# A change to a kernel

A Trainium2 kernel in raw Bass. Each change is traced through the code before it is run; then its result is given, and at the end why.

## The inputs

From the reference program:

~~~python
D_MODEL = 1024
BATCH = 1
SEQ = 512
DEPTH = 1
DEC_BATCH = 8
DEC_SEQ = 8
PAST_LEN = 2048
PAGE_SIZE = 128
ROPE_THETA = 500000.0
EPS = 1e-6
H_A = 8
HKV_A = 2
DH_A = 64
ROT_A = DH_A // 4
H_IDX = 4
D_IDX = 64
ROT_IDX = D_IDX // 4
TOPK_MAX = 256
H_B = 8
DN_B = 64
DR_B = 32
DV_B = 64
D_CQ = 384
D_C = 256
PEER_HEADS = 8
N_KEYS = 128
N_EXPERTS = N_KEYS * N_KEYS
D_KEY = 128
PEER_TOPK = 16
Q_BLOCK = 128
PEER_BLOCK = 128
IN_WIDTHS = (H_A * DH_A, HKV_A * DH_A, HKV_A * DH_A, H_IDX * D_IDX, D_IDX, H_IDX, D_CQ, D_C, DR_B)
IN_OFFSETS = tuple(sum(IN_WIDTHS[:i + 1]) for i in range(len(IN_WIDTHS) - 1))
D_IN = sum(IN_WIDTHS)
D_MIX = H_A * DH_A + H_B * DV_B
kernel_name = "hymba_dsa_mla_peer_step"
_drawn_inputs = setup_inputs
def setup_inputs(seed: int = 0) -> dict:
    key = jax.random.key(seed)
    ks = jax.random.split(key, 32)
    f32 = jnp.float32
    n_pages = PAST_LEN // PAGE_SIZE
    n_used = DEC_BATCH * n_pages
    n_phys = n_used + max(1, n_used // 4)
    def nrm(k, shape, scale=1.0):
        return jax.random.normal(k, shape, f32) * scale
    def gain(k, d):
        return 1.0 + 0.05 * jax.random.normal(k, (d,), f32)
    page_table = jax.random.permutation(ks[7], n_phys)[:n_used].reshape(DEC_BATCH, n_pages).astype(jnp.int32)
    return {
        'x_prompt': nrm(ks[0], (BATCH, SEQ, D_MODEL)),
        'x_sample': nrm(ks[1], (DEC_BATCH, DEC_SEQ, D_MODEL)),
        'cache_a_k': nrm(ks[2], (n_phys, PAGE_SIZE, HKV_A, DH_A)),
        'cache_a_v': nrm(ks[3], (n_phys, PAGE_SIZE, HKV_A, DH_A)),
        'cache_a_kidx': nrm(ks[4], (n_phys, PAGE_SIZE, D_IDX)),
        'cache_b_ckv': nrm(ks[5], (n_phys, PAGE_SIZE, D_C)),
        'cache_b_kpe': nrm(ks[6], (n_phys, PAGE_SIZE, DR_B)),
        'page_table': page_table,
        'g_norm_mix': gain(ks[8], D_MODEL),
        'w_in': nrm(ks[9], (D_MODEL, D_IN), D_MODEL ** -0.5),
        'g_q_a': gain(ks[10], DH_A),
        'g_k_a': gain(ks[11], DH_A),
        'g_k_idx': gain(ks[12], D_IDX),
        'g_cq': gain(ks[13], D_CQ),
        'w_uq': nrm(ks[14], (D_CQ, H_B * (DN_B + DR_B)), D_CQ ** -0.5),
        'g_ckv': gain(ks[15], D_C),
        'w_uk': nrm(ks[16], (D_C, H_B * DN_B), D_C ** -0.5),
        'w_uv': nrm(ks[17], (D_C, H_B * DV_B), D_C ** -0.5),
        'g_q_b': gain(ks[18], DN_B + DR_B),
        'g_k_b': gain(ks[19], DN_B + DR_B),
        'w_out': nrm(ks[20], (D_MIX, D_MODEL), D_MIX ** -0.5),
        'g_norm_ffn': gain(ks[21], D_MODEL),
        'w_peer_q': nrm(ks[22], (D_MODEL, PEER_HEADS * D_KEY), D_MODEL ** -0.5),
        'peer_sub_keys': nrm(ks[23], (PEER_HEADS, 2, N_KEYS, D_KEY // 2), (D_KEY // 2) ** -0.5),
        'peer_u': nrm(ks[24], (N_EXPERTS, D_MODEL), D_MODEL ** -0.5),
        'peer_v': nrm(ks[25], (N_EXPERTS, D_MODEL), PEER_HEADS ** -0.5),
    }
def setup_inputs(seed=0):
    import zlib
    import numpy as np
    out = dict(_drawn_inputs(seed))
    spreads = {}
    factors = {'g_q_a': 3.614, 'g_cq': 3.957, 'g_q_b': 4.176, 'g_k_b': 3.906}
    for name, (base, spread) in spreads.items():
        noise = np.random.default_rng([zlib.crc32(name.encode()), seed]).standard_normal(out[name].shape)
        drawn = base * np.exp(spread * noise) if base else spread * noise
        out[name] = __import__('jax').numpy.asarray(drawn.astype(out[name].dtype))
    for name, factor in factors.items():
        out[name] = (out[name] * factor).astype(out[name].dtype)
    return out
~~~

## The kernel

This version passes the check below. Parts that the changes do not touch are left out, as marked.

~~~python
from contextlib import ExitStack
import concourse.bass as bass
from concourse import mybir
F32 = mybir.dt.float32
I32 = mybir.dt.int32
BF16 = mybir.dt.bfloat16
U32 = mybir.dt.uint32
ALU = mybir.AluOpType
ACT = mybir.ActivationFunctionType
AX = mybir.AxisListType.X
ds = bass.ds
P = 128
D = 1024
SEQ = 512
NB, NT = 8, 8
NTOK = NB * NT
# ... lines 17 to 21 left out
HI, DI = 4, 64
HB, DN, DR, DV = 8, 64, 32, 64
DQK = DN + DR
DCQ, DC = 384, 256
# ... lines 26 to 29 left out
KD = D // P
NTILE = SEQ // P + 1
# ... lines 32 to 42 left out
def program(nc, a, o):
    ctx = ExitStack()
    with ctx:
        def sb(name, shape, dt=F32):
            return ctx.enter_context(nc.sbuf_tensor(name, shape, dt))
        def sem(name):
            return ctx.enter_context(nc.semaphore(name))
        ident = sb("ident", [P, P])
# ... lines 51 to 53 left out
        rope_a = tables[:, SEQ + 384:SEQ + 384 + 16 * NTILE].rearrange("p (s t k) -> p s t k", s=2, t=NTILE)
        rope_b = tables[:, SEQ + 384 + 16 * NTILE:].rearrange("p (s t k) -> p s t k", s=2, t=NTILE)
        g_cols = sb("g_cols", [P, KD + DCQ // P])
# ... lines 57 to 61 left out
        stat = sb("stat", [P, 64])
        xall = sb("xall", [P, NTILE, D])
# ... lines 64 to 96 left out
        w_uq = work.view(DCQ // P, HB * DQK)
        cur = work.view(DIN)
        xn = work.view(D)
        xT = work.view(2, KD, P)
        cqT = work.view(DCQ // P, P)
# ... lines 102 to 104 left out
        cur_sq = [work.view(HA + KVA, DH), work.view(DI), vb[:, NTILE - 1, 0:DCQ], work.view(DC)]
        up_sq = cur[:, 0:2 * HB * DQK]
        ki2 = work.view(2 * DI)
# ... lines 108 to 112 left out
        HBUF_AT = SIZE - 2 * D
        ATT_END = KEPT_END + 11108
        att = Region(KEPT_END, ATT_END)
        s_cur = att.view(2, SEQ)
        P_CUR_AT = att.at
        p_cur = att.view(2, SEQ)
        pT = att.view(2, SEQ)
        o_blk = att.view(2, KD, P)
        assert KTOP_P == P and KTOP_S == 8 * 32
        sel = att.view(3, SEQ)
# ... lines 123 to 125 left out
        early = Region(OT_AT, OT_AT + 4 * D)
        relus = [None, Region(P_CUR_AT, P_CUR_AT + 2 * SEQ).view(HI, 2 * P), early.view(HI, 3 * P), early.view(HI, 4 * P)]
        hbuf = Region(HBUF_AT, HBUF_AT + D).view(D)
        ukT = Region(HBUF_AT, HBUF_AT + D).view(4, DC)
        sk = Region(HBUF_AT + D, SIZE).view(PH * 2, DK // 2)
        after = Region(ATT_END, HBUF_AT)
        g_ffn = after.view(D)
# ... lines 133 to 143 left out
        w_out = after.view(KD, D)
        X_END = 7816
        EXTRA = 6
        ring = [Region(X_END + r * D, KEPT_END).view(D) for r in range(EXTRA)]
        ring.append(tables[:, 0:D])
        ring.append(Region(HBUF_AT + D, SIZE).view(D))
        ring += [Region(W_OUT_PLACE + c * D, W_OUT_PLACE + KD * D).view(D) for c in range(KD)]
# ... lines 151 to 172 left out
        mixer = Region(X_END + EXTRA * D, KEPT_END)
# ... lines 174 to 211 left out
        w_q0 = [X.view(D), X.view(D), ring[0], ring[1], ring[2], ring[EXTRA + 1]]
# ... lines 213 to 221 left out
        h_now = ctx.enter_context(nc.psum_tensor("h_now", [P, D], F32))
        ps = [ctx.enter_context(nc.psum_tensor(f"ps{i}", [P, 512], F32)) if i not in (1, 4) else h_now[:, 512 * (i // 4):512 * (i // 4) + 512] for i in range(8)]
        ident_in = sem("ident_in")
        g_mix_in = sem("g_mix_in")
        const_in = sem("const_in")
        w_in_in = [sem(f"w_in_in{i}") for i in range(4)]
        x0_in = sem("x0_in")
        x_in = sem("x_in")
        weights_in = sem("weights_in")
        x_sum = sem("x_sum")
# ... lines 232 to 238 stand in the diff
        cur_mean = sem("cur_mean")
        cur_root = sem("cur_root")
        cur_normed = sem("cur_normed")
        cur_turned = sem("cur_turned")
        latents_ready = sem("latents_ready")
        up_done = sem("up_done")
        up_ready = sem("up_ready")
        up_mean = sem("up_mean")
        up_root = sem("up_root")
        up_normed = sem("up_normed")
        up_turned = sem("up_turned")
        tile_kept = sem("tile_kept")
        rows_out = sem("rows_out")
        rows_left = sem("rows_left")
        S = {n: sem(n) for n in (
# ... lines 254 to 263 left out
        landed = [sem(f"landed{r}") for r in range(NRING)]
# ... lines 265 to 287 left out
        SHARES = [(38, 54, 3, 4), (100, 160, 2, 3), (167, 184, 1, 2), (258, 275, 1, 2), (362, 480, 3, 5), (480, 496, 1, 2), (SEQ, STEPS, 1, 2)]
        def on_dve(m):
            k = m + LAG
            for k0, k1, part, whole in SHARES:
                if k0 <= k < k1:
                    return m < SEQ and m * part % whole < part
# ... lines 294 to 372 left out
        def unit(n):
# ... lines 374 to 378 left out
            g, c = i // 2, i % 2
            r = slice(64 * c, 64 * c + 64)
# ... lines 381 to 393 stand in the diff
            sp.dma_start(ones[:], a["c_ones"]).then_inc(const_in, 16)
            sp.dma_start(new_keys[:], a["c_new_keys"]).then_inc(const_in, 16)
# ... lines 396 to 398 left out
            def row(name, n):
                return a[name].rearrange("(o d) -> o d", o=1).broadcast_to([P, n])
            sp.dma_start(g_kidx[:], row("g_k_idx", DI)).then_inc(const_in, 16)
            sp.dma_start(g_ckv[:], row("g_ckv", DC)).then_inc(const_in, 16)
            sp.dma_start(g_qk[:, 0, :], row("g_q_b", DQK)).then_inc(const_in, 16)
# ... lines 404 to 409 stand in the diff
                    out = o[f"{dst}_{name}"]
                    rows = out[t * P:(t + 1) * P, :] if dst == "p" else out
# ... lines 412 to 417 stand in the diff
                sp.sem_inc(rows_left, 1)
            sp.wait_ge(cur_normed, NTILE)
# ... lines 420 to 422 left out
            def load_w_out(dst, c0, w, s):
                for k in range(KVA):
                    rows = a["w_out"][k * G * DH:(k + 1) * G * DH, c0:c0 + w].rearrange("(g d) n -> d g n", g=G)
                    sp.dma_start(dst[k * DH:(k + 1) * DH, 0:G, :], rows).then_inc(s, 16)
                sp.dma_start(dst[:, G:, :], a["w_out"][HA * DH:, c0:c0 + w].rearrange("(c p) n -> p c n", p=P)).then_inc(s, 16)
            def load_w_q0(c, s):
                sp.dma_start(w_q0[c % 6][:], a["w_peer_q"][c * P:(c + 1) * P, :]).then_inc(s, 16)
            sp.wait_ge(proj_done, 4 * NTILE)
            sp.dma_start(g_ffn[:], row("g_norm_ffn", D)).then_inc(S["g_ffn_in"], 16)
# ... lines 432 to 434 left out
            load_w_out(w_out, 0, D, S["w_out_in"])
# ... lines 436 to 477 left out
            def y_store(t):
# ... lines 479 to 481 left out
                dst = o["p_y"][t * P:(t + 1) * P, :] if t < NTILE - 1 else o["s_y"]
                sp.dma_start(dst, xall[0:P if t < NTILE - 1 else NTOK, t, :]).then_inc(S["y_out"], 16)
# ... lines 484 to 497 left out
        def _(pool):
            for c in range(KD):
                pool.dma_start(w_in[:, c, :], a["w_in"][c * P:(c + 1) * P, :]).then_inc(w_in_in[c // 2], 16)
# ... lines 501 to 567 left out
        def _(act):
            sc = nc.scalar.activation
            def x_square(t):
                sc(xn[:], xall[:, t, :], ACT.Square, accum_out=stat[:, 0:1]).then_inc(x_sum, 1)
# ... lines 572 to 590 stand in the diff
                for i in range(2):
                    sc(qbT[:, 4 * i:4 * i + 4, cols], ps[i][0:DQK, :].rearrange("p (g k) -> p g k", g=4), ACT.Copy)
                    last = sc(kbT[:, 4 * i:4 * i + 4, cols], ps[6 + i][0:DQK, :].rearrange("p (g k) -> p g k", g=4), ACT.Copy)
# ... lines 594 to 598 left out
                act.wait_ge(up_mean, t + 1)
                sc(stat[:, 32:48], stat[:, 32:48], ACT.Sqrt).then_inc(up_root, 1)
# ... lines 601 to 612 stand in the diff
                sc(ckvT[:], ps[6][:, 0:2 * P].rearrange("p (c k) -> p c k", c=2), ACT.Copy)
                sc(qaT[:, :, cols], ps[0][:].rearrange("p (g k) -> p g k", g=G), ACT.Copy)
# ... lines 615 to 620 left out
                qb2 = qb[:].rearrange("p h d -> p (h d)")
                sc(qb2[:, 0:512], ps[0][:], ACT.Copy)
# ... lines 623 to 630 stand in the diff
            def keep_latents_s():
                act.wait_ge(cur_turned, NTILE)
                for c in range(3):
                    sc(cqT[:, c, :], ps[6][:, c * P:c * P + P], ACT.Copy, scale=g_cols[:, KD + c:KD + c + 1])
# ... lines 635 to 637 left out
            def keep_up_s():
# ... lines 639 to 642 left out
                sc(qiT[:, :, S_COLS], ps[6][:, 256:512].rearrange("p (g k) -> p g k", g=2), ACT.Copy).then_inc(up_ready, 1)
# ... lines 644 to 646 left out
                    last = sc(qbT[:, 4 * i:4 * i + 4, S_COLS], ps[6 + i][0:DQK, :].rearrange("p (g k) -> p g k", g=4), ACT.Copy)
                last.then_inc(tile_kept, 1)
# ... lines 649 to 662 stand in the diff
            def keep_index(i):
                for h in range(HI):
# ... lines 665 to 706 left out
            def norm(t, junk):
                hold(act, S["mixed"], 2 * t + 2)
                sc(junk, xall[:, t, :], ACT.Square, accum_out=stat[:, 40:41]).then_inc(x_sum, 1)
# ... lines 710 to 734 left out
            for n in range(NU):
                blk, kind, nk, q, keys, values, chunk, col, scale = unit(n)
                act.wait_ge(S["biased"], n + 1)
                hold(act, S["p_turned"], n - 1)
                sc(p_cur[:, n % 2, 0:nk], s_cur[:, n % 2, 0:nk], ACT.Exp, scale=scale, bias=stat[:, 2 + n % 2:3 + n % 2],
# ... lines 740 to 804 left out
            def mixer_b(b):
# ... lines 806 to 830 left out
                sc(s_s[:], s_s[:], ACT.Exp, scale=DQK ** -0.5).then_inc(S["b_exped"], 1)
# ... lines 832 to 849 left out
            def index_rows():
                for q in range(5):
                    yield
                    act.wait_ge(S["i_rows"], q + 1)
                    src = ps[3 + 2 * (q % 2)][0:NTOK, :]
                    if q < 4:
                        in_order = i_row[0:NTOK, 0:PAST].rearrange("t (p j) -> t j p", j=PART)
                        sc(in_order[:, 4 * q:4 * q + 4, :], src.rearrange("t (j p) -> t j p", j=4), ACT.Copy).then_inc(S["i_kept"], 1)
                    else:
                        sc(i_row[0:NTOK, PAST:PAST + NT], src[:, 0:NT], ACT.Copy).then_inc(S["i_kept"], 1)
# ... lines 860 to 879 left out
            def mixer_a(b):
# ... lines 881 to 897 left out
                sc(sa_s[:], sa_s[:], ACT.Exp, scale=DH ** -0.5).then_inc(S["a_exped"], 1)
# ... lines 899 to 906 left out
            def latent():
# ... lines 908 to 913 left out
                act.drain()
# ... lines 915 to 927 left out
            for k in range(STEPS):
# ... lines 929 to 934 left out
                if 0 <= m < NCOLS:
# ... lines 936 to 939 left out
                    if not on_dve(m):
                        act.wait_ge(landed[r], landing["v", t, n])
                        sc(ring[r][:], ring[r][:], ACT.Copy, scale=wts[:, t % 2, n:n + 1]).then_inc(S["v_scaled"], 1)
# ... lines 943 to 947 left out
        def _(dve):
            v = nc.vector
            def settle():
                dve.drain()
            def rope(x, n, half, tab, t):
                shape = [P, n, half]
                cos = tab[:, 0, t:t + 1, :].broadcast_to(shape)
                sin = tab[:, 1, t:t + 1, :].broadcast_to(shape)
                x1, x2 = x[:, :, 0:half], x[:, :, half:2 * half]
                tmp = [rt[:, i, 0:n * half].rearrange("p (n k) -> p n k", n=n) for i in range(4)]
# ... lines 958 to 964 left out
                settle()
            def x_norm(t):
# ... lines 967 to 975 stand in the diff
                for sq, (c0, w) in zip(cur_sq, at_cols):
                    x = cur[:, c0:c0 + w]
# ... lines 978 to 986 left out
                v.tensor_scalar(stat[:, 27:28], stat[:, 27:28], 1.0 / DCQ, EPS, ALU.mult, ALU.add)
                v.tensor_scalar(stat[:, 28:29], stat[:, 28:29], 1.0 / DC, EPS, ALU.mult, ALU.add).then_inc(cur_mean, 1)
                dve.wait_ge(cur_root, t + 1)
                v.reciprocal(stat[:, 16:29], stat[:, 16:29])
                settle()
                heads = cur[:, 0:640].rearrange("p (h d) -> p h d", d=DH)
                v.tensor_tensor(heads, heads, stat[:, 16:26].unsqueeze(2).broadcast_to([P, 10, DH]), ALU.mult)
                v.tensor_scalar(cur[:, OCQ:OCQ + DCQ], cur[:, OCQ:OCQ + DCQ], stat[:, 27:28], None, ALU.mult)
# ... lines 995 to 998 left out
                v.tensor_tensor(heads[:, 0:HA], heads[:, 0:HA], g_heads[:, 0:1, :].broadcast_to([P, HA, DH]), ALU.mult)
                v.tensor_tensor(heads[:, HA:], heads[:, HA:], g_heads[:, 1:2, :].broadcast_to([P, KVA, DH]), ALU.mult)
# ... lines 1001 to 1003 left out
                rope(cur[:, OKPE:OKPE + DR].unsqueeze(1), 1, 16, rope_b, t)
                last = v.tensor_copy(ki2[:].rearrange("p (a d) -> p a d", a=2), cur[:, OKI:OKI + DI].unsqueeze(1).broadcast_to([P, 2, DI]))
                if t < NTILE - 1:
                    dve.wait_ge(tile_kept, t + 1)
                    last = v.tensor_copy(kb[:, :, DN:DQK], cur[:, OKPE:OKPE + DR].unsqueeze(1).broadcast_to([P, HB, DR]))
                last.then_inc(cur_normed, 1)
            def norm_up(t):
                dve.wait_ge(up_ready, t + 1)
# ... lines 1012 to 1022 left out
                v.reciprocal(stat[:, 32:32 + n], stat[:, 32:32 + n])
                settle()
                for i, x in reversed(list(enumerate(both))):
# ... lines 1026 to 1040 stand in the diff
            seen = [causal[:, 384 - i * P:384 - i * P + (i + 1) * P] for i in range(4)]
            def sum_index(i):
                dve.wait_ge(S["idx_relu"], HI * i)
# ... lines 1044 to 1048 left out
            def diagonals():
                for h in range(HI):
                    last = v.tensor_scalar(w_diag[0:NTOK, h, :], ident[0:NTOK, 0:NTOK], wi[0:NTOK, 4, h:h + 1], (HI * DI) ** -0.5, ALU.mult, ALU.mult)
                last.then_inc(S["w_diag"], 1)
            sum_index(1)
            def mix_add(t, banks):
                for j, bank in enumerate(banks):
                    dve.wait_ge(S["o_up"], 2 * t + 2 if t < 2 else 4 + KD)
                    x1 = xall[:, t, 512 * j:512 * j + 512]
                    v.tensor_tensor(x1, x1, ps[bank][:], ALU.add).then_inc(S["mixed"], 1)
            def norm(t):
                yield
                dve.wait_ge(x_sum, NTILE + t + 1)
                v.tensor_scalar(stat[:, 41:42], stat[:, 40:41], 1.0 / D, EPS, ALU.mult, ALU.add).then_inc(x_mean, 1)
# ... lines 1063 to 1065 left out
                v.reciprocal(stat[:, 43:44], stat[:, 42:43])
                settle()
                v.scalar_tensor_tensor(hbuf[:], xall[:, t, :], stat[:, 43:44], g_ffn[:], ALU.mult, ALU.mult).then_inc(S["h_row"], 1)
# ... lines 1069 to 1072 left out
            def out(n):
                blk, kind, nk, q, keys, values, chunk, col, scale = unit(n)
# ... lines 1075 to 1078 left out
            def invert(n):
                dve.wait_ge(S["exped"], n + 1)
                v.reciprocal(stat[:, 6 + n % 2:7 + n % 2], stat[:, 4 + n % 2:5 + n % 2])
# ... lines 1082 to 1085 left out
            def choose_experts(t, h0=0, h1=PH):
# ... lines 1087 to 1091 left out
                def top16(values, indices, scores, n):
                    half = n // 2
                    for x in range(n):
                        v.max(values(x)[:, 0:8], scores(x))
                        if x == half - 1:
# ... lines 1097 to 1099 left out
                    for x in range(n):
                        v.max_index(indices(x)[:, 0:8], values(x)[:, 0:8], scores(x))
                        if x == half - 1:
# ... lines 1103 to 1105 left out
                    for x in range(n):
                        v.match_replace(scores(x), values(x)[:, 0:8], scores(x), TAKEN)
                        if x == half - 1:
# ... lines 1109 to 1111 left out
                    for x in range(n):
                        v.max(values(x)[:, 8:16], scores(x))
                        if x == half - 1:
# ... lines 1115 to 1117 left out
                    for x in range(n):
                        v.max_index(indices(x)[:, 8:16], values(x)[:, 8:16], scores(x))
                        if x == half - 1:
# ... lines 1121 to 1125 left out
                for i0, i1, w, at in ((0, 4, TK, 0), (4, TK, 4, 4 * TK)):
                    n = i1 - i0
                    v.tensor_tensor(cand[:, h0:h1, at:at + n * w].rearrange("p h (i j) -> p h i j", i=n), sv[:, h0:h1, 0, i0:i1].unsqueeze(3).broadcast_to([P, heads, n, w]),
                                    sv[:, h0:h1, 1, 0:w].unsqueeze(2).broadcast_to([P, heads, n, w]), ALU.add)
# ... lines 1130 to 1152 left out
                for half in range(2):
                    place = cib[:, half, h0:h1].rearrange("p h k -> p (h k)").unsqueeze(2).broadcast_to([P, heads * TK, TK])
                    v.tensor_tensor(hot[:, h0 * TK:h1 * TK], place, iota16_b.unsqueeze(1).broadcast_to([P, heads * TK, TK]), ALU.is_equal)
# ... lines 1156 to 1158 left out
                    v.tensor_tensor(hot4, hot4, sif[:, h0:h1, half, :].unsqueeze(2).broadcast_to([P, heads, TK, TK]), ALU.mult)
                    settle()
                    yield
                    v.tensor_reduce(esel[:, half, h0:h1], hot4, AX, ALU.add)
# ... lines 1163 to 1166 left out
                v.tensor_tensor(cv[:, h0:h1], cv[:, h0:h1], m_gate[:, h0:h1].unsqueeze(2).broadcast_to([P, heads, TK]), ALU.subtract).then_inc(S["f_centered"], 1)
                yield
                v.scalar_tensor_tensor(experts[:, t, h0 * TK:h1 * TK].unsqueeze(1), esel[:, 0:1, h0:h1].rearrange("p a h k -> p a (h k)"), float(NK),
# ... lines 1170 to 1177 left out
                v.reciprocal(m_gate[:, h0:h1], m_gate[:, h0:h1])
                settle()
                v.tensor_tensor(gates[:, t, h0 * TK:h1 * TK].rearrange("p (h k) -> p h k", h=heads), cv[:, h0:h1], m_gate[:, h0:h1].unsqueeze(2).broadcast_to([P, heads, TK]), ALU.mult)
# ... lines 1181 to 1183 left out
            for n in range(NU):
                blk, kind, nk, q, keys, values, chunk, col, scale = unit(n)
# ... lines 1186 to 1190 left out
                v.tensor_scalar(stat[:, 2 + n % 2:3 + n % 2], stat[:, n % 2:n % 2 + 1], -scale, None, ALU.mult).then_inc(S["biased"], 1)
# ... lines 1192 to 1235 left out
            def mixer_b(b):
# ... lines 1237 to 1273 left out
                v.tensor_scalar(m_diag[0:NTOK, :], ident[0:NTOK, 0:NTOK], stat[0:NTOK, 20:21], None, ALU.mult).then_inc(S["bm_diag"], 1)
# ... lines 1275 to 1277 left out
                v.tensor_tensor(s_s[:], s_s[:], ps[2][:, P:P + NTOK].unsqueeze(1).broadcast_to([P, NPG + 1, NTOK]), ALU.subtract).then_inc(S["b_centered"], 1)
# ... lines 1279 to 1291 left out
            def index():
# ... lines 1293 to 1295 left out
                for b in range(NB):
# ... lines 1297 to 1301 left out
                    v.scalar_tensor_tensor(w_relu[:, NPG:, :], ps[5][:, 0:HI * NT].unsqueeze(1), 0.0, w, ALU.max, ALU.mult).then_inc(S["i_evac"], 1)
# ... lines 1303 to 1421 left out
            def mixer_a(b):
                for j in range(12):
                    for i, (g0, g1) in enumerate(((0, 8), (8, 16), (16, 17))):
                        if j == (5, 9, 11)[i]:
                            n = g1 - g0
                            dve.wait_ge(S["a_scored"], 3 * b + i + 1)
                            m = sel_s[:, g0:g1, b * NT:(b + 1) * NT].unsqueeze(2).broadcast_to([P, n, HA, NT])
# ... lines 1429 to 1438 left out
                v.tensor_scalar(a_diag[0:NTOK, :], ident[0:NTOK, 0:NTOK], stat[0:NTOK, 22:23], None, ALU.mult).then_inc(S["am_diag"], 1)
# ... lines 1440 to 1442 left out
                v.tensor_tensor(sa_s[:], sa_s[:], ps[5][:, 0:NTOK].unsqueeze(1).broadcast_to([P, NPG + 1, NTOK]), ALU.subtract).then_inc(S["a_centered"], 1)
# ... lines 1444 to 1450 left out
                v.reciprocal(stat[0:NTOK, 23:24], ps[3][0:NTOK, P:P + 1])
# ... lines 1452 to 1456 left out
            def mix_sample():
# ... lines 1458 to 1460 left out
                for j, bank in enumerate((3, 5)):
                    x1 = xall[:, NTILE - 1, 512 * j:512 * j + 512]
                    v.tensor_tensor(x1, x1, ps[bank][:], ALU.add).then_inc(S["mixed"], 1)
                yield
            def y_add(t):
# ... lines 1466 to 1468 left out
                for j, bank in enumerate((3, 5)):
                    n = P if t < NTILE - 1 else NTOK
                    x1 = xall[0:n, t, 512 * j:512 * j + 512]
# ... lines 1472 to 1482 left out
            for k in range(STEPS):
# ... lines 1484 to 1499 left out
                if 0 <= m < NCOLS and on_dve(m):
# ... lines 1501 to 1504 left out
                    v.scalar_tensor_tensor(xall[:, t, :], ring[r][:], wts[:, t % 2, n:n + 1], xall[:, t, :], ALU.mult, ALU.add).then_inc(S["v_mixed"], 1)
# ... lines 1506 to 1514 left out
            v.tensor_tensor(accT[:, :, 0:NTOK], accT[:, :, 0:NTOK], accT[:, :, NTOK:2 * NTOK], ALU.add).then_inc(S["accT_s"], 1)
            all_of(y_add(NTILE - 1))
# ... lines 1517 to 1530 stand in the diff
                for c in range(k0, k1):
                    last = te.matmul(ps[2 + i][:, 0:w], xT[:, t % 2, c, :], w_in[:, c, c0:c0 + w], start=(c == 0), stop=(c == KD - 1))
                if k1 == KD:
                    last.then_inc(proj_done, 1)
            def turn_cur(t):
                pe.wait_ge(cur_normed, t + 1)
                pe.wait_ge(tile_kept, t + 1)
                for g in range(G):
                    te.transpose(ps[0][:, g * P:(g + 1) * P], cur[:, g * P:(g + 1) * P], ident[:])
                te.transpose(ps[1][:, 0:P], cur[:, OKA:OKA + P], ident[:])
                for c in range(3):
                    te.transpose(ps[1][:, (c + 1) * P:(c + 2) * P], cur[:, OCQ + c * P:OCQ + (c + 1) * P], ident[:])
                for c in range(2):
                    te.transpose(ps[6][:, c * P:(c + 1) * P], cur[:, OCKV + c * P:OCKV + (c + 1) * P], ident[:])
                te.transpose(ps[6][:, 2 * P:3 * P], ki2[:], ident[:])
                for c in range(2):
                    last = te.transpose(ps[7][:, c * P:(c + 1) * P], cur[:, OQI + c * P:OQI + (c + 1) * P], ident[:])
                last.then_inc(cur_turned, 1)
            def up(t):
# ... lines 1550 to 1555 left out
                    te.matmul(ps[6][:], ckvT[:, c, :], w_uk[:, c, :], start=(c == 0), stop=(c == 1))
                for c in range(2):
                    last = te.matmul(ps[7][:], ckvT[:, c, :], w_uv[:, c, :], start=(c == 0), stop=(c == 1))
# ... lines 1559 to 1566 stand in the diff
                    last = te.transpose(ps[6 + h // 4][0:DQK, (h % 4) * P:(h % 4 + 1) * P], kb[:, h, :], ident[:])
                last.then_inc(up_turned, 1)
            def project(t):
                pe.wait_ge(xT_ready, t + 2)
                project_group(t + 1, 0)
                if t:
                    turn_qk(t - 1)
                project_group(t + 1, 1)
                turn_cur(t)
# ... lines 1576 to 1584 stand in the diff
                pe.wait_ge(tile_kept, NTILE)
                for c in range(3):
                    te.transpose(ps[6][:, c * P:(c + 1) * P], cur[:, OCQ + c * P:OCQ + (c + 1) * P], ident[:])
                te.transpose(ps[6][:, 3 * P:], ki2[:], ident[:])
                for g in range(G):
                    last = te.transpose(ps[7][:, g * P:(g + 1) * P], cur[:, g * P:(g + 1) * P], ident[:])
                last.then_inc(cur_turned, 1)
            def up_s():
# ... lines 1593 to 1597 left out
                for c in range(2):
                    last = te.transpose(ps[6][:, 256 + c * P:256 + (c + 1) * P], cur[:, OQI + c * P:OQI + (c + 1) * P], ident[:])
                last.then_inc(up_done, 1)
            def turn_q_s():
                pe.wait_ge(up_normed, NTILE)
# ... lines 1603 to 1609 stand in the diff
                for i, (c0, w) in enumerate(group_cols(DIN)):
# ... lines 1611 to 1619 stand in the diff
                for h in range(HI):
                    if i == 1:
                        pe.wait_ge(cur_ready, 4 * (NTILE - 1) + h + 1)
# ... lines 1623 to 1630 left out
            def prepare():
# ... lines 1632 to 1638 left out
                for i in range(2):
                    hold(pe, S["qabs_ready"], i)
                    for h in range(4):
                        for c in range(2):
                            last = te.transpose(ps[6 + h // 2][0:DN, (h % 2) * DC + c * P:(h % 2) * DC + (c + 1) * P], w_uk[:, c, (4 * i + h) * DN:(4 * i + h + 1) * DN], ident[:])
# ... lines 1644 to 1656 left out
                for h in range(PH):
                    last = te.transpose(ps[6 + h // 4][:, (h % 4) * P:(h % 4 + 1) * P], sk[:, 2 * h:2 * h + 2, :].rearrange("p a d -> p (a d)"), ident[:])
                last.then_inc(S["sk_turned"], 1)
            def score(n):
                blk, kind, nk, q, keys, values, chunk, col, scale = unit(n)
                te.matmul(ps[n % 2][:, 0:nk], q, keys, start=True, stop=True).then_inc(S["scored"], 1)
            def attend(n):
                blk, kind, nk, q, keys, values, chunk, col, scale = unit(n)
# ... lines 1665 to 1669 left out
            def turn_o(blk):
# ... lines 1671 to 1678 left out
                for c in range(KD):
                    last = te.transpose(ps[6 + c // 4][:, (c % 4) * P:(c % 4 + 1) * P], o_blk[:, blk % 2, c, :], ident[:])
# ... lines 1681 to 1697 left out
            def score_keys(j, bank):
                for x in range(4):
                    h, half = 4 * (j // 2) + x, j % 2
                    r = slice(64 * half, 64 * half + 64)
                    last = te.matmul(ps[bank][:, x * P:(x + 1) * P], qpT[r, h, :], skT[r, h, :], start=True, stop=True)
                last.then_inc(S["routed"], 1)
            def first_route():
                pe.wait_ge(S["h_row"], 1)
                pe.wait_ge(S["oT_ready"], 3)
                for c in range(KD):
                    last = te.transpose(ps[6 + c // 4][:, (c % 4) * P:(c % 4 + 1) * P], hbuf[:, c * P:(c + 1) * P], ident[:])
# ... lines 1709 to 1735 left out
            for n in range(NU):
# ... lines 1737 to 1739 left out
                for k in range(blk + 1):
                    last = te.transpose(ps[2 + n % 2][:, k * P:(k + 1) * P], p_cur[:, n % 2, k * P:(k + 1) * P], ident[:])
# ... lines 1742 to 1762 left out
            def route(t, packed=False):
# ... lines 1764 to 1766 left out
                for c in range(KD):
                    last = te.transpose(ps[3 + 2 * (c // 4)][:, (c % 4) * P:(c % 4 + 1) * P], hbuf[:, c * P:(c + 1) * P], ident[:])
# ... lines 1769 to 1793 left out
            def mixer_b(b):
                n0 = (NPG + 1) * b
                cols = slice(b * NT, (b + 1) * NT)
                for q in range(NPG + 4):
# ... lines 1798 to 1801 left out
                    if 0 <= g <= NPG:
                        dst = ps[0][:, 3 * P:3 * P + NTOK].rearrange("p (h t) -> p h t", h=HB)
# ... lines 1804 to 1829 left out
                te.transpose(ps[2][0:NTOK, 0:P], m_s[:], ident[:]).then_inc(S["bm_turned"], 1)
# ... lines 1831 to 1852 left out
            def index():
                for b in range(NB):
# ... lines 1855 to 1865 left out
                    for g in range(NPG + 1):
                        dst = (ps[3][:, g * 32:g * 32 + 32] if g < NPG else ps[5][:, 0:32]).rearrange("p (h t) -> p h t", h=HI)
# ... lines 1868 to 1872 left out
            def index_rows():
                pe.wait_ge(S["i_summed"], NB)
                for q, (g0, n) in enumerate(group_cols(NPG + 1, 4)):
                    hold(pe, S["i_kept"], q - 1)
                    for g in range(n):
                        last = te.transpose(ps[3 + 2 * (q % 2)][0:NTOK, g * P:(g + 1) * P], i_all[:, g0 + g, :], ident[:])
# ... lines 1879 to 1881 left out
            def chosen_keys():
# ... lines 1883 to 1886 left out
                for q in range(2):
                    for g in range(8):
                        last = te.transpose(ps[3 + 2 * q][:, g * NTOK:(g + 1) * NTOK], i_row[0:NTOK, (8 * q + g) * P:(8 * q + g + 1) * P], ident[0:NTOK, 0:NTOK])
# ... lines 1890 to 1892 left out
                te.transpose(ps[3][0:NT, 0:NTOK], news_of(), ident[0:NTOK, 0:NTOK]).then_inc(S["i_back"], 1)
# ... lines 1894 to 1897 left out
            def mixer_a(b):
# ... lines 1899 to 1901 left out
                for q in range(6):
# ... lines 1903 to 1914 left out
                    if q < 5:
# ... lines 1916 to 1920 left out
                        for g in range(n):
                            last = te.transpose(ps[3][:, g * P:(g + 1) * P], k_s[:, g0 + g, :], ident[:])
# ... lines 1923 to 1927 left out
                te.transpose(ps[3][0:NTOK, 0:P], a_m[:], ident[:]).then_inc(S["am_turned"], 1)
# ... lines 1929 to 1946 left out
                te.transpose(ps[5][:, 0:NTOK], oa_s[0:NTOK, :], ident[0:NTOK, 0:NTOK]).then_inc(S["ao_turned"], 1)
# ... lines 1948 to 1969 left out
            def y_turn(t):
# ... lines 1971 to 1982 left out
                for c in range(KD):
                    last = te.transpose(ps[3 + 2 * (c // 4)][0:n, (c % 4) * P:(c % 4 + 1) * P], accT[:, c, 0:n], ident[:])
# ... lines 1985 to 1993 left out
            for k in range(STEPS):
                m = k - LAG - 1
                if 0 <= m < NCOLS and not on_dve(m):
# ... lines 1997 to 2005 left out
                    for c in range(KD):
                        last = te.matmul(ps[6 + c // 4][:, (c % 4) * P:(c % 4 + 1) * P], ring[r][:, c * P:(c + 1) * P], ident[:], is_transpose=True,
# ... lines 2008 to 2012 left out
_INS = ["x_prompt", "x_sample", "cache_a_k", "cache_a_v", "cache_a_kidx", "cache_b_ckv", "cache_b_kpe", "page_table",
        "g_norm_mix", "w_in", "g_q_a", "g_k_a", "g_k_idx", "g_cq", "w_uq", "g_ckv", "w_uk", "w_uv", "g_q_b", "g_k_b",
        "w_out", "g_norm_ffn", "w_peer_q", "peer_sub_keys", "peer_u", "peer_v"]
_OUTS = [("p_y", (SEQ, D)), ("s_y", (NTOK, D)),
         ("p_a_k", (SEQ, 128)), ("p_a_v", (SEQ, 128)), ("p_a_kidx", (SEQ, DI)), ("p_b_ckv", (SEQ, DC)), ("p_b_kpe", (SEQ, DR)),
         ("s_a_k", (NTOK, 128)), ("s_a_v", (NTOK, 128)), ("s_a_kidx", (NTOK, DI)), ("s_b_ckv", (NTOK, DC)), ("s_b_kpe", (NTOK, DR))]
_SHAPES = [(1, SEQ, D), (NB, NT, D), (1, SEQ, KVA, DH), (1, SEQ, KVA, DH), (1, SEQ, DI), (1, SEQ, DC), (1, SEQ, DR),
           (NB, NT, KVA, DH), (NB, NT, KVA, DH), (NB, NT, DI), (NB, NT, DC), (NB, NT, DR)]
def shape_constants():
# ... lines 2022 to 2024 left out
    pos[:NTILE - 1] = np.arange(SEQ, dtype=f).reshape(NTILE - 1, P)
    pos[NTILE - 1, :NTOK] = np.tile(PAST + np.arange(NT, dtype=f), NB)
    def rope(n_rot):
        half = n_rot // 2
        inv = (f(THETA) ** (-np.arange(half, dtype=f) * f(2.0) / f(n_rot))).astype(f)
        ang = (pos[:, :, None] * inv[None, None, :]).astype(f)
        tab = np.stack([np.cos(ang), np.sin(ang)]).astype(f)
        return np.ascontiguousarray(tab.transpose(2, 0, 1, 3))
    j = np.arange(SEQ + 384)[None, :] - 384
# ... lines 2034 to 2037 left out
    return {"c_ones": np.ones((P, P), f), "c_new_keys": new_keys, "c_new_rows": new_rows, "c_eighth": (np.arange(P) % (PAGE // 16)).astype(f).reshape(P, 1), "c_iota16": np.tile(np.arange(TK, dtype=f), (P, 1)),
            "c_ident": np.eye(P, dtype=f), "c_rope_a": rope(16), "c_rope_b": rope(32), "c_causal": causal}
def kernel(**inputs):
    import numpy as _np
# ... lines 2042 to 2044 left out
    nc = _bacc.Bacc("TRN2", target_bir_lowering=False, num_devices=1)
    arrays, aps = {}, {}
# ... lines 2047 to 2052 stand in the diff
    outs = {n: nc.dram_tensor("out_" + n, s, _mybir.dt.float32, kind="ExternalOutput").ap() for n, s in _OUTS}
    program(nc, aps, outs)
    r = _run(nc, [{"in_" + n: x for n, x in arrays.items()}], core_ids=[0]).results[0]
    return tuple(r["out_" + n].reshape(s) for (n, _), s in zip(_OUTS, _SHAPES))
~~~

## The check

Each version is built for the chip and then run in the instruction-level simulator with its race detector on. The run must end, and the outputs must be finite and agree with the reference within bounds. A version can fail by a data race, a semaphore race, a deadlock, NaN or inf, wrong values, a read of memory that it has not written, or a refusal by the build. The simulator fills memory that was never written with NaN and refuses most reads of bytes that still belong to an earlier tile. The race detector takes semaphore waits and drains, with what follows from them, as order. Queue order serves between TensorE's matmuls and transposes, except in the row-tile case below; on another engine it does not order a compute instruction's write after an earlier compute instruction's read, whatever the distance. It also counts as data races, when nothing orders them, two engines on one PSUM bank and 32-partition quadrant, reads included; two matmuls from different row tiles of one tiling mode into one bank and quadrant; and two Pool instructions in which different Q7 cores both read or both write the same 16 partitions, the cores being counted from each operand's start partition. A wait on an engine's compute instruction covers its earlier compute instructions. Most reads of SBUF or PSUM bytes last written under another tensor's name are refused, padding included.

## Change 1, to the kernel above

~~~diff
--- before.py
+++ after.py
@@ -232,7 +232,7 @@
         x_mean = sem("x_mean")
         x_root = sem("x_root")
         x_normed = sem("x_normed")
-        x_turned = sem("x_turned")
+        xT_in = sem("xT_in")
         xT_ready = sem("xT_ready")
         proj_done = sem("proj_done")
         cur_ready = sem("cur_ready")
@@ -381,13 +381,13 @@
             return blk, kind, nk, qaT[r, g, rows], kaT[r, 0:nk], [va[:, k, c * DH:(c + 1) * DH] for k in range(blk + 1)], g, 64 * c, DH ** -0.5
         @block.sync
         def _(sp):
+            def load_xT(t):
+                sp.dma_start(xT[:, t % 2, :, :].rearrange("p c k -> p (c k)"), a["x_turned"][t * P:(t + 1) * P, :]).then_inc(xT_in, 16)
+            load_xT(0)
+            sp.dma_start(g_cols[:, 0:KD], a["g_norm_mix"]).then_inc(g_mix_in, 16)
+            sp.dma_start(g_cols[:, KD:], a["g_cq"]).then_inc(g_mix_in, 16)
             sp.dma_start(xall[:, 0, :], a["x_prompt"][0, 0:P, :]).then_inc(x0_in, 16)
             sp.dma_start(ident[:], a["c_ident"]).then_inc(ident_in, 16)
-            sp.dma_start(ki2[0:KD, :], a["g_norm_mix"].rearrange("(c p) -> c p", p=P)).then_inc(g_mix_in, 16)
-            sp.dma_start(ki2[KD:KD + DCQ // P, :], a["g_cq"].rearrange("(c p) -> c p", p=P)).then_inc(g_mix_in, 16)
-            sp.dma_start(xall[:, 1:4, :], a["x_prompt"][:, P:, :].rearrange("a (t p) d -> p (a t) d", p=P)).then_inc(x_in, 16)
-            for half in range(2):
-                sp.dma_start(xall[NTOK * half:NTOK * (half + 1), 4, :], a["x_sample"].rearrange("a t d -> (a t) d")).then_inc(x_in, 16)
             sp.dma_start(rope_a[:], a["c_rope_a"]).then_inc(const_in, 16)
             sp.dma_start(rope_b[:], a["c_rope_b"]).then_inc(const_in, 16)
             sp.dma_start(causal[:], a["c_causal"]).then_inc(const_in, 16)
@@ -404,6 +404,13 @@
             sp.dma_start(g_qk[:, 1, :], row("g_k_b", DQK)).then_inc(const_in, 16)
             sp.dma_start(g_heads[:, 0, :], row("g_q_a", DH)).then_inc(const_in, 16)
             sp.dma_start(g_heads[:, 1, :], row("g_k_a", DH)).then_inc(const_in, 16)
+            sp.wait_ge(w_in_in[2], 32)
+            sp.wait_ge(xT_ready, 1)
+            load_xT(1)
+            sp.wait_ge(w_in_in[3], 32)
+            sp.dma_start(xall[:, 1:4, :], a["x_prompt"][:, P:, :].rearrange("a (t p) d -> p (a t) d", p=P)).then_inc(x_in, 16)
+            for half in range(2):
+                sp.dma_start(xall[NTOK * half:NTOK * (half + 1), 4, :], a["x_sample"].rearrange("a t d -> (a t) d")).then_inc(x_in, 16)
             def store(t, dst):
                 n = P if dst == "p" else NTOK
                 for name, c0, w in (("a_k", OKA, 128), ("a_v", OVA, 128), ("a_kidx", OKI, DI), ("b_ckv", OCKV, DC), ("b_kpe", OKPE, DR)):
@@ -412,6 +419,9 @@
                     sp.dma_start(rows, cur[0:n, c0:c0 + w]).then_inc(rows_out, 16)
             sp.sem_inc(rows_left, 1)
             for t in range(NTILE - 1):
+                if t + 2 < NTILE:
+                    sp.wait_ge(proj_done, 4 * (t + 1))
+                    load_xT(t + 2)
                 sp.wait_ge(cur_normed, t + 1)
                 store(t, "p")
                 sp.wait_ge(rows_out, 16 * 5 * (t + 1))
@@ -572,19 +582,15 @@
             def x_scale(t):
                 act.wait_ge(x_mean, t + 1)
                 sc(stat[:, 2:3], stat[:, 1:2], ACT.Sqrt).then_inc(x_root, 1)
-            def keep_x(t):
-                act.wait_ge(x_turned, t + 1)
-                for c in range(KD):
-                    last = sc(xT[:, t % 2, c, :], ps[c // 4][:, (c % 4) * P:(c % 4 + 1) * P], ACT.Copy, scale=g_cols[:, c:c + 1])
-                last.then_inc(xT_ready, 1)
             def keep_projected(t):
+                act.wait_ge(x_normed, t + 1)
                 for i, (c0, w) in enumerate(group_cols(DIN)):
                     act.wait_ge(proj_done, 4 * t + i + 1)
                     src, dst = ps[2 + i][:, 0:w], cur[:, c0:c0 + w]
                     if i == 0:
                         src = src.rearrange("p (k g d) -> p k g d", k=KVA, g=G)
                         dst = dst.rearrange("p (g k d) -> p k g d", k=KVA, g=G)
-                    sc(dst, src, ACT.Copy).then_inc(cur_ready, 1)
+                    sc(dst, src, ACT.Copy, scale=stat[:, 56 + t:57 + t]).then_inc(cur_ready, 1)
             def keep_qk(t):
                 cols = slice(t * P, (t + 1) * P)
                 act.wait_ge(up_turned, t + 1)
@@ -601,12 +607,12 @@
             def project(t):
                 cols = slice(t * P, (t + 1) * P)
                 root_cur(t)
-                if t + 2 < NTILE:
-                    x_square(t + 2)
+                if t == 0:
+                    act.wait_ge(x_in, 48)
+                x_square(t + 1)
                 if t:
                     keep_qk(t - 1)
-                if t + 2 < NTILE:
-                    x_scale(t + 2)
+                x_scale(t + 1)
                 act.wait_ge(cur_turned, t + 1)
                 for c in range(3):
                     sc(cqT[:, c, :], ps[1][:, P + c * P:2 * P + c * P], ACT.Copy, scale=g_cols[:, KD + c:KD + c + 1])
@@ -623,8 +629,6 @@
                 sc(qb2[:, 512:768], ps[1][:, 0:256], ACT.Copy)
                 sc(kb[:, :, 0:DN], ps[6][:].rearrange("p (h d) -> p h d", h=HB), ACT.Copy)
                 sc(vb[:, t, :], ps[7][:], ACT.Copy).then_inc(up_ready, 1)
-                if t + 2 < NTILE:
-                    keep_x(t + 2)
                 root_up(t)
                 keep_projected(t + 1)
             S_COLS = slice(SAMP, SAMP + P)
@@ -649,14 +653,7 @@
             act.wait_ge(x0_in, 16)
             x_square(0)
             x_scale(0)
-            act.wait_ge(g_mix_in, 33)
-            sc(g_cols[:], ps[7][:, 0:KD + DCQ // P], ACT.Copy)
-            act.drain()
-            keep_x(0)
-            act.wait_ge(x_in, 48)
-            x_square(1)
-            x_scale(1)
-            keep_x(1)
+            act.wait_ge(g_mix_in, 32)
             keep_projected(0)
             for t in range(NTILE - 1):
                 project(t)
@@ -967,9 +964,10 @@
                 dve.wait_ge(x_sum, t + 1)
                 v.tensor_scalar(stat[:, 1:2], stat[:, 0:1], 1.0 / D, EPS, ALU.mult, ALU.add).then_inc(x_mean, 1)
                 dve.wait_ge(x_root, t + 1)
-                v.reciprocal(stat[:, 3:4], stat[:, 2:3])
-                settle()
-                v.tensor_scalar(xn[:], xall[:, t, :], stat[:, 3:4], None, ALU.mult).then_inc(x_normed, 1)
+                v.reciprocal(stat[:, 56 + t:57 + t], stat[:, 2:3]).then_inc(x_normed, 1)
+            def scale_x(t):
+                dve.wait_ge(xT_in, 16 * (t + 1))
+                v.tensor_tensor(xT[:, t % 2, :, :], xT[:, t % 2, :, :], g_cols[:, 0:KD].unsqueeze(2).broadcast_to([P, KD, P]), ALU.mult).then_inc(xT_ready, 1)
             def norm_cur(t):
                 dve.wait_ge(cur_ready, 4 * (t + 1))
                 at_cols = ((0, 640), (OKI, DI), (OCQ, DCQ), (OCKV, DC))
@@ -1026,15 +1024,17 @@
                     v.tensor_tensor(x[:], x[:], stat[:, 32 + HB * i:40 + HB * i].unsqueeze(2).broadcast_to([P, HB, DQK]), ALU.mult)
                 settle()
                 v.tensor_tensor(qb[:], qb[:], g_qk[:, 0:1, :].broadcast_to([P, HB, DQK]), ALU.mult).then_inc(up_normed, 1)
+            dve.wait_ge(g_mix_in, 32)
+            scale_x(0)
             x_norm(0)
-            dve.wait_ge(x_turned, 1)
-            x_norm(1)
+            scale_x(1)
             dve.wait_ge(const_in, NCONST)
             v.tensor_tensor(g_qk[:, 0, :], g_qk[:, 0, :], g_qk[:, 1, :], ALU.mult).then_inc(tile_kept, 1)
             for t in range(NTILE - 1):
                 norm_cur(t)
+                x_norm(t + 1)
                 if t + 2 < NTILE:
-                    x_norm(t + 2)
+                    scale_x(t + 2)
                 norm_up(t)
             norm_cur(NTILE - 1)
             rows = [sel[:, i - 1, 0:(i + 1) * P] for i in range(1, 4)]
@@ -1517,14 +1517,6 @@
         @block.tensor
         def _(pe):
             te = nc.tensor
-            pe.wait_ge(ident_in, 16)
-            pe.wait_ge(g_mix_in, 32)
-            te.transpose(ps[7][:, 0:KD + DCQ // P], ki2[0:KD + DCQ // P, :], ident[0:KD + DCQ // P, 0:KD + DCQ // P]).then_inc(g_mix_in, 1)
-            def turn_x(t):
-                pe.wait_ge(x_normed, t + 1)
-                for c in range(KD):
-                    last = te.transpose(ps[c // 4][:, (c % 4) * P:(c % 4 + 1) * P], xn[:, c * P:(c + 1) * P], ident[:])
-                last.then_inc(x_turned, 1)
             def project_group(t, i, k0=0, k1=KD):
                 c0, w = group_cols(DIN)[i]
                 pe.wait_ge(cur_ready, 4 * (t - 1) + i + 1)
@@ -1559,8 +1551,6 @@
                 last.then_inc(up_done, 1)
             def turn_qk(t):
                 pe.wait_ge(up_normed, t + 1)
-                if t + 2 < NTILE:
-                    pe.wait_ge(xT_ready, t + 3)
                 for h in range(HB):
                     te.transpose(ps[h // 4][0:DQK, (h % 4) * P:(h % 4 + 1) * P], qb[:, h, :], ident[:])
                 for h in range(HB):
@@ -1576,9 +1566,6 @@
                 project_group(t + 1, 2, 0, KD // 2)
                 up(t)
                 project_group(t + 1, 2, KD // 2, KD)
-                if t + 2 < NTILE:
-                    pe.wait_ge(up_ready, t + 1)
-                    turn_x(t + 2)
                 project_group(t + 1, 3)
             def turn_cur_s():
                 pe.wait_ge(cur_normed, NTILE)
@@ -1603,7 +1590,6 @@
                 for h in range(HB):
                     last = te.transpose(ps[6 + h // 4][0:DQK, (h % 4) * P:(h % 4 + 1) * P], qb[:, h, :], ident[:])
                 last.then_inc(up_turned, 1)
-            turn_x(0)
             pe.wait_ge(xT_ready, 1)
             for c in range(KD):
                 pe.wait_ge(w_in_in[c // 2], 32)
@@ -1611,9 +1597,8 @@
                     last = te.matmul(ps[2 + i][:, 0:w], xT[:, 0, c, :], w_in[:, c, c0:c0 + w], start=(c == 0), stop=(c == KD - 1))
                     if c == KD - 1:
                         last.then_inc(proj_done, 1)
-                if c == KD - 3:
-                    turn_x(1)
             pe.wait_ge(weights_in, 48)
+            pe.wait_ge(ident_in, 16)
             for t in range(NTILE - 1):
                 project(t)
             def score_index(i):
@@ -2047,6 +2032,10 @@
     for name in _INS:
         arrays[name] = _np.ascontiguousarray(inputs[name])
     arrays["page_table"] = _np.ascontiguousarray(_np.repeat(arrays["page_table"].T, P // NPG, axis=0))
+    x = _np.concatenate([arrays["x_prompt"].reshape(SEQ, D), arrays["x_sample"].reshape(NTOK, D), arrays["x_sample"].reshape(NTOK, D)])
+    arrays["x_turned"] = _np.ascontiguousarray(x.reshape(NTILE, P, KD, P).transpose(0, 3, 2, 1)).reshape(NTILE * P, D)
+    for name in ("g_norm_mix", "g_cq"):
+        arrays[name] = _np.ascontiguousarray(arrays[name].reshape(-1, P).T)
     arrays.update(shape_constants())
     for name, x in arrays.items():
         aps[name] = nc.dram_tensor("in_" + name, x.shape, _mybir.dt.from_np(x.dtype), kind="ExternalInput").ap()
~~~

### Trace

1. The diff, hunk by hunk.
 - Semaphores: `x_turned` goes, `xT_in` comes.
 - SP start: `load_xT(0)` into `xT[:, 0]`; `g_cols` filled by two DMAs on `g_mix_in`; the `ki2` loads go; the `xall[:, 1:5]` loads move down.
 - SP after constants: waits on `w_in_in[2]` and `xT_ready`, `load_xT(1)`, wait on `w_in_in[3]`, then the three `x_in` loads.
 - SP store loop: for t = 0, 1, 2, `load_xT(t + 2)` behind `proj_done >= 4(t+1)`.
 - ACT: `keep_x` goes; `keep_projected` waits `x_normed` and scales by `stat[:, 56+t]`; `project` squares tile t+1; the start waits `g_mix_in >= 32`.
 - DVE: `x_norm` ends at a reciprocal into `stat[:, 56+t]`; `scale_x` multiplies `xT` in place.
 - PE: all `turn_x` calls, their waits on `xT_ready` and `up_ready`, and the gain transpose go; `ident_in` moves.
 - Host: `x_turned` is built and the gains are turned.

2. Host layout. The stack has 512 + 64 + 64 = 640 rows, reshaped to [5, 128, 8, 128] and transposed to (t, p, c, k). Row `t*P + p`, column `c*128 + k` holds x[token k, feature 128c + p], what `xT[p, t%2, c, k]` needs. The doubled sample equals the two halves in `xall[:, 4]`. The gains become [128, 8] and [128, 3], matching both slices of `g_cols`. This closes on shapes.

3. Arithmetic. `scale_x` multiplies by the feature gain with `g_cols[:, 0:KD].unsqueeze(2)`; the PSUM output has tokens on partitions, and ACT multiplies each by its reciprocal root. The norm factor commutes with the projection. A [P, 1] scale is legal on ACTIVATE. `stat` is 64 wide and the columns are 56 to 60. Values close.

4. Are `stat[:, 0:3]` safely reused? ACT's next square writes column 0 after the previous `x_scale` waited `x_mean`, so DVE has read it. DVE writes column 1 for t+1 after waiting `x_root >= t+1`. ACT writes column 2 for t+1 after `keep_projected(t)` waited `x_normed >= t+1`, which covers the reciprocal. The `xn` junk is ordered between squares by the same round trip. Counts reach 5, and later `norm` expects `x_sum >= NTILE + t + 1`. Closed.

5. Who fills inputs before their reads? ACT waits `x0_in` for tile 0 and `x_in >= 48` before `x_square(1)`. DVE waits `g_mix_in >= 32` before `scale_x(0)`, ACT before its own gain use. PE waits `ident_in` before its first remaining transpose in `project(0)`. None of these reads precedes its load.

6. PSUM after the removed waits. `turn_qk(t)` dropped `xT_ready >= t+3`, which guarded banks 0 and 1 against the old x transposes; those are gone. Its `up_normed` wait follows `up_ready`, hence ACT's evacuations of ps[0], ps[1], ps[6], ps[7]. `turn_cur` retains `tile_kept`. Banks close.

7. Does a cycle arise? At t = 0 DVE runs `norm_cur(0)`, needing ACT's `root_cur(0)`; then `x_norm(1)` needs `x_sum >= 2`, given by `x_square(1)`. ACT's `x_scale(1)` then gets `x_mean`. At t = 2, ACT's `keep_qk(1)` waits `up_turned >= 2`; PE gives it after `project_group(3, 0)`, which needs `xT_ready >= 4`, supplied by `scale_x(3)` in DVE trip 1, before `norm_up(1)`. Load 3 needs only `proj_done >= 8`, plus the store of tile 0. At t = 3, `x_norm(4)` follows and no load is made. `keep_projected(4)` waits `x_normed >= 5`, its last value. No cycle appears.

8. Is the xT data overwritten early? Load 2 goes into slot 0 behind `proj_done >= 4`, the end of tile 0's matmuls; load 3 into slot 1 behind 8; load 4 into slot 0 behind 12. Each group's last matmul increments once, so PE's reads are over. The buffer reuse itself is ordered.

9. Can different loads meet one `xT_in` wait? DVE waits `16 * (t + 1)`: 16, 32, 48, 64, 80. Load 1 is issued after `xT_ready >= 1`, which implies DVE passed 16, so loads 0 and 1 cannot mix. Load 2 is issued after `proj_done >= 4`. That comes from tile 0's matmuls, needing `xT_ready >= 1` and the `w_in_in` semaphores, nothing from load 1. SP's waits between are `w_in_in[3]` and `proj_done`; neither is load 1's completion. Load 1 and load 2 can therefore be in flight together while DVE waits for 32.

10. Does the queue order them? Both go out on SP. The Trainium skill's DMA page says completion is not FIFO per issuing engine, and that two in-flight DMAs on one semaphore can satisfy a wait before the earlier one has landed. With 16 from load 0, any 16 from the engines of loads 1 and 2 reach 32. `scale_x(1)` could then touch `xT[:, 1]` before all of load 1 is there.

11. Do later trips repair it? Load 3 waits `proj_done >= 8` and the tile 0 stores. Tile 1's projection passes through `up(0)`; ACT's latents for it follow `x_scale(1)`, which needs only DVE's `x_mean` in `x_norm(1)`, printed before `scale_x(2)`. So nothing confirms load 2 at 48 before load 3 is issued. For load 4, `proj_done >= 12` passes `turn_qk(0)`, which needs `up_normed >= 1`, and that follows `scale_x(2)`, not `scale_x(3)`. Loads 3 and 4 overlap likewise at the wait for 64. By contrast, `rows_out` is waited in full before the next tile's stores, and `landed` and `w_in_in` are split.

12. Weighing. Values, PSUM, stat columns and progress hold. The fault is `xT_in`, a single counter with a new load issued before the former load's wait is passed, first at DVE's wait for 32. The damage in simulated timing may never show, since load 1 is issued well ahead, but the ordering is missing on every schedule. The unfinished data read is the same fault's consequence; the ambiguous wait is met first. The forecast is a semaphore race.

Verdict before the run: it fails with a semaphore race (chance of passing: 27 in 100).

### Result

The version failed with a semaphore race.

~~~text
SemaphoreRace: DVE (I-8298) waits for semaphore $114 xT_in >= 32, which can be met by SP (I-73) (incremented it to 32) and also by SP (I-80) (incremented it to 48): on hardware the wait may pass after either.
~~~

## Trying a fix

Step 9 found it: I-8298 is DVE's `xT_in >= 32` wait in `scale_x(1)`, I-73 matches load 1, I-80 load 2. Each load must be issued after the former's full count. An SP wait supplies that, also for the pairs of step 11, without another semaphore.

~~~diff
--- before.py
+++ after.py
@@ -422,4 +422,5 @@
                 if t + 2 < NTILE:
                     sp.wait_ge(proj_done, 4 * (t + 1))
+                    sp.wait_ge(xT_in, 16 * (t + 2))
                     load_xT(t + 2)
                 sp.wait_ge(cur_normed, t + 1)
~~~

SP now sees 32, 48 and 64 before loads 2, 3 and 4, so their increments follow those that each DVE wait counts. Load 1 already follows the first wait. The awaited loads are issued earlier and depend on nothing later on SP, so no cycle is added. The remaining risk is a fault this one hid, perhaps in left-out lines that relied on the removed waits or drain, or on the `stat` columns from 56. Chance of passing: 82 in 100.

The patched version passed the check.

The run confirms that SP's wait on `xT_in` removes the race and brings no cycle or wrong value in the check; the patched version was not run on a chip. The patch cures the fault and gives up overlap between successive `xT` loads. "Each load must be issued after the former's full count" is too strong: issue after DVE has passed its wait for the former load serves too, as would one semaphore per slot, on the printed order.

## Why change 1 failed

The deciding rule comes from the message and from the Trainium skill's DMA page: two DMAs in flight on one semaphore can pass a wait before the earlier one has landed. By that page a chip could be harmed, with `scale_x(1)` multiplying stale parts of `xT[:, 1]` (not run).

Before the change no DMA wrote `xT`. ACT's `keep_x` filled it and alone raised `xT_ready`, and the `x_in` loads were awaited together at their full count.

The trace in hindsight. The verdict was right. Steps 9 and 10 decided it and hold: load 2 was gated by a count that owes nothing to load 1, and a DMA's place in the queue does not order its completion. Step 11's further pairs follow from the printed order, but the report does not name them. The repair covers them with the waits for 48 and 64. The patched version's pass settles, for the check, the points on stat columns, banks and progress in steps 4, 6 and 7.

To carry over. When a change streams DMAs into a double buffer on one semaphore with rising thresholds, check that each new load is issued only after the consumer has passed its wait for the previous load, or after that load's full count has been awaited; a wait that proves the slot free does not prove either.
